# A change to a kernel

A Trainium2 kernel in Tile. Each change is traced through the code before it is run; then its result is given, and at the end why.

## The inputs

From the reference program:

~~~python
D_MODEL = 1024
BATCH = 1
SEQ = 256
DEPTH = 2
GRID_W = 64
CTX_LEN = 256
RW_HEADS = 6
RW_HEAD_DIM = 64
RW_WIDTH = 384
RW_DECAY_LORA = 64
RW_AAA_LORA = 64
RW_GATE_LORA = 128
RW_GN_EPS = 64e-5
S5_GROUPS = 16
S5_GROUP_CH = 16
S5_WIDTH = 256
S5_STATE = 64
S5_DT_MIN = 1e-3
S5_DT_MAX = 1e-1
ML_HEADS = 4
ML_HEAD_DIM = 96
ML_WIDTH = 384
ML_CHUNK = 64
ML_EPS = 1e-5
D_FF = 2816
N_BRANCH = 3
N_MOD = 9
LN_EPS = 1e-5
DEEPNORM_ALPHA = (2.0 * DEPTH) ** 0.25
DEEPNORM_BETA = (8.0 * DEPTH) ** -0.25
CONV_COLS = 3 * RW_WIDTH + 2 * ML_WIDTH
IN_SPLITS = (CONV_COLS, ML_WIDTH, ML_WIDTH, 4 * ML_HEADS, S5_WIDTH, RW_DECAY_LORA, RW_AAA_LORA, RW_GATE_LORA, N_BRANCH * D_MODEL)
IN_WIDTH = CONV_COLS + 2 * ML_WIDTH + 4 * ML_HEADS + S5_WIDTH + RW_DECAY_LORA + RW_AAA_LORA + RW_GATE_LORA + N_BRANCH * D_MODEL
kernel_name = 'hybrid_rwkv7_s5_mlstm_prefix_dit'
~~~

The reference program's inputs, by name, type and shape:

~~~text
x: float32 [1, 256, 1024]
c: float32 [1, 1024]
ctx: float32 [1, 256, 1024]
c_ctx: float32 [1024]
ada_w: float32 [2, 1024, 9216]
ada_b: float32 [2, 9216]
ln_g: float32 [2, 3, 1024]
ln_b: float32 [2, 3, 1024]
ffn_w_gate: float32 [2, 2, 1024, 2816]
ffn_w_up: float32 [2, 2, 1024, 2816]
ffn_w_down: float32 [2, 2, 2816, 1024]
w_in: float32 [2, 1024, 6288]
conv_w: float32 [2, 3, 3, 1920]
rw_w0: float32 [2, 2, 384]
rw_w_up: float32 [2, 2, 64, 384]
rw_a0: float32 [2, 2, 384]
rw_a_up: float32 [2, 2, 64, 384]
rw_g_up: float32 [2, 128, 384]
rw_k_k: float32 [2, 384]
rw_k_a: float32 [2, 384]
rw_r_k: float32 [2, 6, 64]
rw_gn_g: float32 [2, 384]
rw_gn_b: float32 [2, 384]
s5_a_re: float32 [2, 2, 16, 64]
s5_a_im: float32 [2, 2, 16, 64]
s5_log_dt: float32 [2, 2, 16]
s5_b_re: float32 [2, 2, 16, 64, 16]
s5_b_im: float32 [2, 2, 16, 64, 16]
s5_c_re: float32 [2, 2, 16, 16, 64]
s5_c_im: float32 [2, 2, 16, 16, 64]
s5_d: float32 [2, 256]
s5_glu_w: float32 [2, 256, 256]
s5_glu_b: float32 [2, 256]
ml_gate_b: float32 [2, 2, 2, 4]
ml_norm_g: float32 [2, 384]
up_rw: float32 [2, 384, 1024]
up_s5: float32 [2, 256, 1024]
up_ml: float32 [2, 384, 1024]
br_gate_b: float32 [2, 3072]
w_out: float32 [2, 1024, 1024]
~~~

## The kernel

This version passes the check below. Parts that the changes do not touch are left out, as marked.

~~~python
import numpy as np
import concourse.bass as bass
import concourse.tile as tile
from concourse import mybir
F32 = mybir.dt.float32
F32R = mybir.dt.float32r
AF = mybir.ActivationFunctionType
OP = mybir.AluOpType
AX = mybir.AxisListType.X
PSUM = bass.MemoryType.PSUM
DRAM = bass.MemoryType.DRAM
ALPHA = 4.0 ** 0.25
# ... lines 13 to 123 left out
class Net:
    def __init__(self, tc, I, out, dump=None):
        self.tc, self.nc, self.I, self.out = tc, tc.nc, I, out
# ... lines 127 to 139 left out
    def split(self, x, hi, lo, eng=None):
        nc = self.nc
        nc.scalar.activation(hi, x, AF.Copy)
# ... lines 143 to 174 left out
    def small(self, name="mx"):
        return self.pp.tile([128, 512], F32, name=name, tag="mx", bufs=self.pbufs[1])
    def prep(self, name):
        return self.pp.tile([128, 512], F32, name=name, tag="mp", bufs=self.pbufs[2])
# ... lines 179 to 197 left out
    def ada_first(self, pool, c):
# ... lines 199 to 207 left out
        ps = self.small("ada")
# ... lines 209 to 216 left out
        def rest():
            r = pool.tile([128, 512], F32, name="adar", tag="adar", bufs=1)
            nc.vector.tensor_copy(r, ps)
            pt = self.small("adat")
# ... lines 221 to 238 left out
    def pivot(self):
        nc = self.nc
        pm = self.small("piv")
# ... lines 242 to 265 left out
    def norm_stats(self, pool, v):
# ... lines 267 to 269 left out
        pb = self.small("lnb")
# ... lines 271 to 284 left out
    def norm_end(self, pool, l, j, v, nxt, stats):
        nc = self.nc
        V, A = nc.vector, nc.scalar
# ... lines 288 to 291 left out
        if nxt is None:
            for k in range(8):
                x = self.t[:, k, w]
                V.tensor_tensor(x, x, mean, op=OP.subtract)
                V.tensor_tensor(x, x, rstd, op=OP.mult)
# ... lines 297 to 308 left out
        for k in range(8):
            x = self.t[:, k, w]
            V.tensor_tensor(x, x, mean, op=OP.subtract)
            V.tensor_tensor(x, x, rstd, op=OP.mult)
# ... lines 313 to 330 left out
    def ffn(self, pool, l, j, vecs, gate, nxt, slots, ahead=None, rest=None):
        nc = self.nc
        tok = (256 * vecs[0], 512)
        both = len(vecs) == 2
# ... lines 335 to 337 left out
        def gate_up(f, W, r):
            a, b = r
            U = self.U(a, b)
            pg = self.dense("pg")
            self.mm3(pg[:, :b - a], W[0], U, K8)
            pu = self.dense("pu")
            self.mm3(pu[:, :b - a], W[1], U, K8)
            glu(f, r, pg, pu)
        def glu(f, r, pg, pu):
            a, b = r
            s = pool.tile([128, 512], F32, name="s", tag="tmp", bufs=3)
            nc.scalar.activation(s[:, a:b], pg[:, :b - a], AF.Silu)
# ... lines 350 to 362 left out
        for f0, f1 in ((0, 8), (8, 16), (16, 22)):
            f = f0
            if rest and f0 == 0:
                with self.pool("first") as ip:
                    then = self.ada_first(ip, 0)
                    W = [load(0)]
                    pp = [[self.dense(n) for n in ("pg", "pu")] for f in (0, 1)]
# ... lines 370 to 441 left out
    def s5_small(self, pool, l):
        nc, tt = self.nc, self.nc.vector.tensor_tensor
        ts = nc.vector.tensor_scalar
        T = lambda n: pool.tile([128, 16], F32, name=n, tag="s5" + n, bufs=1)
# ... lines 446 to 515 left out
    def s5_prep(self, pool, l, small, ada):
        ext = pool.tile([128, 2, 20, 32], F32, name="s5ext", tag="s5ext", bufs=1)
        self.nc.vector.memset(ext[:, :, 4:10], 0.0)
        ph, lb, lc, d8 = small
# ... lines 520 to 554 left out
    def s5_pair(self, pool, l, i, ph, lb, lc, d8, ext):
        nc = self.nc
        st = {}
        T = lambda n, shape: pool.tile(shape, F32, name=n, tag=n, bufs=1)
        v2 = lambda x: x.rearrange("p (d i) k -> p d i k", d=2)[:, :, i]
        def angles():
# ... lines 561 to 568 left out
            for r, (x, y, op) in enumerate(((0, 1, OP.subtract), (1, 0, OP.add))):
                nc.scalar.activation(t[:, r, :, 0:16], v2(ph[0][:, r]), AF.Copy)
# ... lines 571 to 573 left out
        def tables():
            t = T("s5tab", [128, 4, 2, 128])
            z = lambda x: x.rearrange("p (s c) -> p s c", s=2)
            for q, (r, f) in enumerate(((0, 1.0), (1, -1.0), (1, 1.0), (1, -1.0))):
                nc.scalar.activation(t[:, q, 0], st["e"][:, r, 0], AF.Copy, scale=f)
                nc.scalar.activation(z(t[:, q, 1]), z(st["e"][:, r, 1])[:, :, ::-1], AF.Copy, scale=f)
# ... lines 580 to 608 left out
        def turn():
            ps = self.small("s5s")
# ... lines 611 to 615 left out
            nc.scalar.activation(st["m"][:, 128:640], ps, AF.Copy)
        def within():
# ... lines 618 to 620 left out
            ps = self.small("s5k")
# ... lines 622 to 624 left out
            nc.scalar.activation(dg, ident[:, 96:128], AF.Copy, scale=d8[:, i:i + 1])
# ... lines 626 to 630 left out
            for s in range(4):
                for t in range(4):
                    q = 32 * (3 + s - t if t >= s else s - t)
                    nc.scalar.activation(st["m"][32 * s:32 * s + 32, 32 * t:32 * t + 32], ps[q:q + 32, 0:32] if t >= s else ps[q:q + 32, 32:64], AF.Copy)
# ... lines 635 to 654 left out
        A = self.nc.scalar
        e.tensor_scalar(x, x, PI_DN, -PI_DN, op0=OP.min, op1=OP.max)
        A.activation(sn, x, AF.Sin)
        A.activation(t, x, AF.Sin, scale=0.5)
# ... lines 659 to 692 left out
    def mixer(self, l, pool):
        nc = self.nc
        A, G = nc.scalar, nc.gpsimd
# ... lines 696 to 772 left out
        def take(i, ps, a, b):
            if i < 9:
                w = self.P("conv", 9, 9 * i)
                x = zp.tile([128, 512], F32, name="cz", tag="cz", bufs=3)
                A.activation(x[:, a:b], ps, AF.Copy)
                A.activation(z[i][:, a:b], ps, AF.Copy, scale=w[:, 4:5])
                self.conv(x, 128, w, z[i], range(a // 256, b // 256))
            elif i == 9:
                A.activation(wa[0][0:64, a:b], ps[0:64], AF.Tanh)
                A.activation(wa[1][64:128, a:b], ps[64:128], AF.Copy)
# ... lines 783 to 785 left out
            elif i < 13:
                for q in range(4):
                    for t in range(4):
                        o = us[32 * t:32 * t + 32, 4 * (i - 11) + q, a // 4:b // 4]
                        (nc.vector.tensor_copy if t == 3 else lambda o, x: A.activation(o, x, AF.Copy))(o, ps[32 * q:32 * q + 32, t::4])
            else:
                x = stage.tile([128, 512], F32, name="st", tag="st", bufs=2)
                A.activation(x[:, a:b], ps, AF.Copy)
                A.dma_start(zml[i - 13 if i < 19 else 6][:, a:b], x[:, a:b])
        with self.pool(f"ml{l}") as mp:
            with self.pool(f"s5w{l}") as sw:
                us = sw.tile([128, 8, 128], F32, name="s5us")
                W = [self.nextw(self.I["win"][l, i]) for i in (11, 12)]
                for v in range(2):
                    for i, w in zip((11, 12), W):
                        a, b = 256 * v, 256 * v + 256
                        take(i, self.win(l, i, a, b, w, self.prep if v else None), a, b)
# ... lines 803 to 806 left out
            for y in range(2):
                tts = range(2, 4) if last and y else range(4)
                for t2 in (tts[:2], tts[2:]):
# ... lines 810 to 822 left out
                    for t in t2:
                        x = stage.tile([128, 512], F32, name="st", tag="st", bufs=2)
                        if y == 0:
                            A.activation(x[:, :384], pv[t][:, :384], AF.Copy)
# ... lines 827 to 830 left out
            for i in range(8):
# ... lines 832 to 837 left out
                A.activation(o[:, a:], x[:, a:], AF.Copy, scale=w[:96, 4:5])
# ... lines 839 to 859 left out
        with self.pool(f"sb{l}", "right") as stage, self.pool(f"rw{l}") as rp:
            self.rp = rp
            if last:
                self.branches(rp, "am", 12, 256, 0)
# ... lines 864 to 869 left out
    def mlstm(self, l, pool, qk, zvo, pg, outs):
        nc = self.nc
        V, A, G, T = nc.vector, nc.scalar, nc.gpsimd, nc.tensor
        tt, ts = V.tensor_tensor, V.tensor_scalar
# ... lines 874 to 876 left out
        V.memset(vt[:, :, :, 96:97], 1.0)
# ... lines 878 to 882 left out
        for n in ("F", "a", "M", "bc", "iw"):
            rows[n] = pool.tile([R, 512], F32, name="g" + n)
            if n != "F":
                V.memset(rows[n], 0.0)
        F, a, M, bc, iw = rows.values()
        I, lf, m, em = a, F, bc, bc
        one = pool.tile([R, 256], F32, name="gone")
        V.memset(one, 1.0)
        V.memset(F, 0.0)
        bI = pool.tile([R, 1], F32, name="glbi")
        V.memset(bI, 0.0)
        for d in range(2):
            nc.sync.dma_start(F[32 * d:32 * d + 4, :], pg[32 * d:32 * d + 4, :])
            nc.sync.dma_start(I[32 * d:32 * d + 4, :], pg[64 + 32 * d:68 + 32 * d, :])
            nc.sync.dma_start(bI[32 * d:32 * d + 4], self.I["pm"][l][64 + 32 * d:68 + 32 * d, PM["glb"]:PM["glb"] + 1])
        A.activation(F, F, AF.Identity, bias=self.P("glb")[0:R])
        A.activation(I, I, AF.Identity, bias=bI)
        A.activation(M, F, AF.Abs)
        A.activation(M, M, AF.Exp, scale=-1.0)
        A.activation(M, M, AF.Ln, bias=self.cst[0:R, C_EPS + 2:C_EPS + 3])
        V.scalar_tensor_tensor(lf, F, 0.0, M, op0=OP.min, op1=OP.subtract)
        m0 = pool.tile([R, 4], F32, name="m0")
        V.memset(m0, 0.0)
# ... lines 906 to 909 left out
        for s in range(2):
            for d in range(2):
                V.tensor_tensor_scan(seq(bc, d, s), one[rd[d]], seq(lf, d, s), 0.0, op0=OP.mult, op1=OP.add)
        tt(a, I, bc, op=OP.subtract)
        for s in range(2):
            for d in range(2):
                V.tensor_tensor_scan(seq(M, d, s), seq(a, d, s), seq(a, d, s), m0[rd[d], s:s + 1], op0=OP.max, op1=OP.max)
# ... lines 917 to 921 left out
        A.activation(em, m, AF.Exp, scale=-1.0)
# ... lines 923 to 926 left out
        pc = self.small("pcol")
# ... lines 928 to 932 left out
        A.activation(col.rearrange("p a b c -> p (a b c)"), pc[:, :12 * R], AF.Copy)
        c0 = pool.tile([96, 2, 4, 97], F32, name="c0")
        kw = pool.tile([128, 2, 2, 4, 96], F32, name="kw", tag="kw")
        for st in range(2):
            pk = self.prep("pk")
# ... lines 938 to 942 left out
        for d in range(2):
            pc0 = self.small("pc0")
# ... lines 945 to 947 left out
            A.activation(c0[:, d].rearrange("p h c -> p (h c)"), pc0[:96, :388], AF.Copy)
        for s in outs:
            hs = pool.tile([128, 2, 4, 96], F32, name="hs", tag="hs", bufs=1)
            S = slice(256 * s, 256 * s + 256)
            for h in range(4):
                sc = self.small("sc")
# ... lines 954 to 957 left out
                for d in range(2):
                    r = 32 * d + h
                    mb = self.prep("mb")
# ... lines 961 to 971 left out
                po = self.small("po")
# ... lines 973 to 980 left out
                if s == 0:
                    A.activation(x, pr, AF.Copy)
                else:
                    pi = self.small("pi")
# ... lines 985 to 993 left out
                V.scalar_tensor_tensor(dn, col[:, 1, 2 * s:2 * s + 2, h:h + 33:32], 2.0, dn, op0=OP.mult, op1=OP.max)
                V.reciprocal(dn, dn)
                tt(x[:, :, :, 0:96], x[:, :, :, 0:96], dn.unsqueeze(3).to_broadcast([128, 2, 2, 96]), op=OP.mult)
                tt(hs[:, :, h, :], x[:, :, 0, 0:96], x[:, :, 1, 0:96], op=OP.add)
            V.scalar_tensor_tensor(hs.rearrange("p t h c -> p (t h c)"), ot[:, 2 * s:2 * s + 2, :].rearrange("p t c -> p (t c)"), 1.0,
# ... lines 999 to 1002 left out
            V.tensor_reduce(mu, h3, axis=AX, op=OP.add)
# ... lines 1004 to 1008 left out
            V.tensor_reduce(mu, sq, axis=AX, op=OP.add)
# ... lines 1010 to 1012 left out
            for ft in range(3):
                py = self.prep("pyt")
# ... lines 1015 to 1017 left out
                A.activation(y, py[:, :256], AF.Copy, scale=self.P("mlg", 1, ft))
                nc.gpsimd.dma_start(self.Y[2 + ft][:, S], y)
    def s5(self, l, pool, us, outs):
        nc = self.nc
        V, A, G, T = nc.vector, nc.scalar, nc.gpsimd, nc.tensor
        tt, ts = V.tensor_tensor, V.tensor_scalar
# ... lines 1024 to 1030 left out
        for i in range(8):
# ... lines 1032 to 1039 left out
            pv = self.prep("s5v")
# ... lines 1041 to 1050 left out
            for r in range(2):
                q = z[:, r, 128:192][:, ::-1]
                V.tensor_tensor_scan(q, mg(1, 64), q, 0.0, op0=OP.mult, op1=OP.add)
            for r in range(2):
                q = z[:, r, 0:128]
                V.tensor_tensor_scan(q, mg(0, 128), q, 0.0, op0=OP.mult, op1=OP.add)
            for r in range(2):
                q = z[:, r, 192:256][:, ::-1]
                V.tensor_tensor_scan(q, mg(1, 64), q, z[:, r, 128:129], op0=OP.mult, op1=OP.add)
# ... lines 1060 to 1063 left out
            py = self.small("s5y")
# ... lines 1065 to 1072 left out
            for t in range(4):
                A.activation(y[32 * (i % 4):32 * (i % 4) + 32, i // 4, a0 + t::4], py[32 * t:32 * t + 32, c0:128], AF.Copy)
# ... lines 1075 to 1079 left out
        for mt in range(2):
            pq = self.small("pglu")
# ... lines 1082 to 1090 left out
    def head_rsqrt(self, sq, col, op, g, ind):
        ps = self.prep("phs")
# ... lines 1093 to 1104 left out
    def rwkv(self, l, pool, z, wa, gd, outs, filler):
        nc = self.nc
        V, A, G, T = nc.vector, nc.scalar, nc.gpsimd, nc.tensor
        tt, ts = V.tensor_tensor, V.tensor_scalar
# ... lines 1109 to 1121 left out
        HP = [slice(0, 64), slice(64, 128)]
        QP = [[slice(64 * p + 32 * b, 64 * p + 32 * b + 32) for b in range(2)] for p in range(2)]
        Z = pool.tile([128, 6, 64], F32, name="zz", tag="zz", bufs=3)
        V.memset(Z, 0.0)
        E = [pool.tile([128, 4, 6, 64], F32, name=f"e{p}") for p in range(2)]
# ... lines 1127 to 1129 left out
        def keys(sp, s):
# ... lines 1131 to 1139 left out
            def scale():
                for f in range(3):
                    pn = self.prep("pn")
# ... lines 1143 to 1145 left out
        def gated(s, gq):
            gq = gq[:, :768].rearrange("p (f t) -> p f t", f=3)
            gup = self.P("gup", 384)
            for f in range(3):
                pgg = self.small("pgg")
                T.matmul(pgg[:, :256], gup[:, 128 * f:128 * f + 128], gd[:, 256 * s:256 * s + 256], start=True, stop=True)
                A.activation(gq[:, f], pgg[:, :256], AF.Copy, scale=0.5)
            return gq
        def normed(sp, s, y, gq, bon):
            sq = sp.tile([128, 3, 256], F32, name="ysq", tag="ysq", bufs=1)
            col = sp.tile([128, 12], F32, name="ycol", tag="ycol", bufs=len(outs))
            def means():
                for f in range(3):
                    A.activation(gq[:, f], gq[:, f], AF.Copy, scale=self.P("gng", 1, f))
                self.dump(f"rw_y{l}{s}", y)
                for f in range(3):
                    pm = self.small("pym")
# ... lines 1163 to 1167 left out
            def scale():
                for f in range(3):
                    pm = self.prep("pyr")
# ... lines 1171 to 1177 left out
        for s in range(2):
# ... lines 1179 to 1182 left out
            KR, BT, AM, bon = {}, {}, {}, []
# ... lines 1184 to 1192 left out
            with self.pool(f"rwp{l}{s}") as sp:
# ... lines 1194 to 1197 left out
                for x, y in zip(css, bks):
                    G.memset(x[:, :, 0:1], 1.0)
                    G.memset(y[HP[0], :, 0], 0.0)
# ... lines 1201 to 1206 left out
                def front(i):
                    d, f = divmod(i, 3)
                    pw = self.prep("pw")
                    pa = pw[:, 256:512]
                    T.matmul(pw[:, :256], lora[:, d, 128 * f:128 * f + 128], wa[0][:, S], start=True, stop=True)
                    T.matmul(pa, lora[:, d, 128 * f:128 * f + 128], wa[1][:, S], start=True, stop=True)
                    sg, av = X("sg"), X("av", 2)
                    A.activation(sg, fl(pw[:, :256], d), AF.Tanh, scale=0.5, bias=self.half[:, 24 + i:25 + i])
                    A.activation(av, fl(pa, d), AF.Tanh, scale=0.5, bias=self.half[:, 30 + i:31 + i])
                    tanhs[i] = sg, av
                def mid(i):
                    d, f = divmod(i, 3)
                    sg, av = tanhs[i]
                    ts(sg, sg, 0.5, 0.5, op0=OP.mult, op1=OP.add)
                    cs, e2, cx = X("cs", 2), X("e2"), css[i % 2]
                    V.tensor_tensor_scan(cs, seg, sg, 0.0, op0=OP.mult, op1=OP.add)
                    A.activation(e2, cs, AF.Exp, scale=CDEC, bias=cst[:, C_EPS + 3:C_EPS + 4])
                    A.activation(cx[:, :, 1:65], c4(cs), AF.Exp, scale=-CDEC)
                    if full and d == 0:
                        kd = pool.tile([128, 256], F32, name="bon", tag="bon", bufs=3 * len(outs))
                        bon.append(kd)
                    else:
                        kd = X("kd")
                    G.tensor_scalar(kd, av, ka[:, f:f + 1], ka1[:, f:f + 1], op0=OP.mult, op1=OP.add)
                    G.tensor_tensor(kd, kd, fl(K[f][:, S], d), op=OP.mult)
                    V.scalar_tensor_tensor(av, av, 1.0, fl(kn[:, f], d), op0=OP.add, op1=OP.mult)
                    kr = pool.tile([128, 4, 2, 64], F32, name="kr", tag="kr", bufs=6)
                    KR[d, f] = kr
                    bk = bks[i % 2]
                    tt(bk[:, :, 1], c4(av), c4(e2), op=OP.mult)
                    tt(kr[:, :, 0], c4(fl(kn[:, f], d)), cx[:, :, 0:64], op=OP.mult)
                    tt(bk[:, :, 2], c4(kd), c4(e2), op=OP.mult)
                    A.activation(bk[HP[1], :, 0], bk[HP[1], :, 2], AF.Copy)
                    if full:
                        G.tensor_tensor(kr[:, :, 1], c4(fl(R[f][:, S], d)), cx[:, :, 1:65], op=OP.mult)
                    A.activation(WC[:, :, i], cx[:, :, 64], AF.Copy)
                    if full and d:
                        G.tensor_tensor(bon[f], bon[f], fl(kd, d), op=OP.add)
                        G.tensor_tensor(bon[f], bon[f], R[f][:, S], op=OP.mult)
                def back(i):
                    d, f = divmod(i, 3)
                    bk, kr = bks[i % 2], KR[d, f]
                    bt = pool.tile([128, 2, 4, 64], F32, name="btm", tag="btm", bufs=6)
                    BT[d, f] = bt
                    pA = [self.prep("pA") for p in range(2)]
                    by = [bk[:, :, 1 - p:3 - p].rearrange("p c a t -> p c (a t)") for p in range(2)]
                    k3 = kr.rearrange("p c a t -> p c (a t)")
                    for c in range(4):
                        for p in range(2):
                            T.matmul(pA[p][:, 128 * c:128 * c + w], by[p][HP[p], c], k3[HP[p], c, :w], start=True, stop=True)
                    for p in range(2):
                        am = pool.tile([128, 4, 128], F32, name="am", tag="am", bufs=12)
                        AM[d, f, p] = am
                        tt(am[:, :, :w], pA[p].rearrange("p (c t) -> p c t", c=4)[:, :, :w], mask[:, :, :w], op=OP.mult)
                        u = 12 * d + 4 * f
                        for b in range(2):
                            q = QP[p][b]
                            nc.sync.dma_start(nt[q, u:u + 4, :], am[q, :, 32 * b:32 * b + 32])
                    pt = self.prep("pt")
                    for c in range(4):
                        for p in range(2):
                            T.matmul(pt[:, 256 * p + 64 * c:256 * p + 64 * c + 64], by[p][:, c], ident[:, HP[p]], start=True, stop=True)
                    A.activation(bt.rearrange("p a c t -> p (a c t)"), pt, AF.Copy)
                def values(i):
                    d, f = divmod(i, 3)
                    v = VV[f][:, S]
                    if d:
                        v = pool.tile([128, 256], F32, name="vrev", tag="vrev", bufs=1)
                        A.activation(v, VV[f][:, S][:, ::-1], AF.Copy)
                    pv = self.small("pvt")
                    for c in range(4):
                        for p in range(2):
                            T.matmul(pv[HP[1 - p], 64 * c:64 * c + 64], v[HP[p], 64 * c:64 * c + 64], ident[HP[p], HP[p]],
                                     start=True, stop=True)
                    for p in range(2):
                        A.activation(E[p][HP[1 - p], :, i, :], pv[HP[1 - p], :256].rearrange("p (c t) -> p c t", c=4), AF.Copy)
                front(0)
                mid(0)
                front(1)
                for i in range(6):
                    if i < 5:
                        mid(i + 1)
                    if i < 4:
                        front(i + 2)
                    filler(fill["unit"])
                    back(i)
                    values(i)
                xp.__exit__(None, None, None)
            with self.pool(f"rws{l}{s}", "right") as sp:
                Q = lambda n, t=None: sp.tile([128, 32, 32], F32, name=n, tag=t or n)
                F = lambda x: x.rearrange("p a b -> p (a b)")
                lt, xs, xd = Q("lt"), Q("xs"), Q("xd")
                G.memset(xs, 0.0)
                G.memset(F(xs)[:, 0:1024:33], 1.0)
                V.transpose(lt, nt.rearrange("p u t -> p t u"))
                parts = (("sola", 0, SOLVE), ("solb", SOLVE, 31))
                for t in range(31):
                    n = 31 - t
                    filler(fill["step"])
                    work = []
                    for k, c0, c1 in parts:
                        most = max((31 - i) * (min(c1, i + 1) - c0) for i in range(31))
                        c1 = min(c1, t + 1)
                        if c1 > c0:
                            m = c1 - c0
                            x = sp.tile([128, most], F32, name=k, tag=k, bufs=1)[:, :n * m]
                            work.append((c0, c1, m, x.rearrange("p (n m) -> p n m", n=n)))
                    for c0, c1, m, x in work:
                        tt(x, lt[:, t + 1:32, t:t + 1].to_broadcast([128, n, m]), xs[:, t:t + 1, c0:c1].to_broadcast([128, n, m]), op=OP.mult)
                    for c0, c1, m, x in work:
                        tt(xs[:, t + 1:32, c0:c1], xs[:, t + 1:32, c0:c1], x, op=OP.subtract)
                    if t == 8 and full:
                        gq = gated(s, pool.tile([128, 1024], F32, name="gq", tag="nt", bufs=1))
                yd = Q("yd", "lt")
                V.transpose(xd, xs.rearrange("p t j -> p j t"))
                V.transpose(F(yd), F(xs))
                zs = sp.tile([128, 24, 32], F32, name="zs", tag="zs")
                filler(fill["inv"])
                def copy(g, out, x, f=1.0):
                    if g:
                        ts(out, x, f, None, op0=OP.mult)
                    else:
                        A.activation(out, x, AF.Copy, scale=f)
                def diagonal(p, b):
                    copy(b, yf[QP[p][b], :, 32 * b:32 * b + 32], yd[QP[p][b], :, 0:24].rearrange("p t u -> p u t"))
                for g in range(2):
                    pz = self.small("pzz")
                    for n in range(12):
                        u = 12 * g + n
                        for p in range(2):
                            T.matmul(pz[QP[p][1], 32 * n:32 * n + 32], AM[g, n // 4, p][QP[p][0], n % 4, 32:64], xd[QP[p][0], :, u],
                                     start=True, stop=True)
                    for p in range(2):
                        copy(g, zs[QP[p][1], 12 * g:12 * g + 12, :].rearrange("p u t -> p (u t)"), pz[QP[p][1], :384])
                    diagonal(0, g)
                filler(fill["inv"])
                for g in range(2):
                    pz = self.small("pzy")
                    for n in range(12):
                        u = 12 * g + n
                        for p in range(2):
                            T.matmul(pz[QP[p][0], 32 * n:32 * n + 32], zs[QP[p][1], u, :], yd[QP[p][1], :, u], start=True, stop=True)
                    diagonal(1, g)
                    for p in range(2):
                        copy(g, yf[QP[p][0], 12 * g:12 * g + 12, 32:64], pz[QP[p][0], :384].rearrange("p (u t) -> p u t", t=32), -1.0)
            with self.pool(f"rwc{l}{s}", "right") as sp:
                todo = []
                if s == 0:
                    kn, todo = keys(sp, 1)
                elif first:
                    todo = normed(sp, 0, yk, gated(0, sp.tile([128, 768], F32, name="gqk")), first)
                if full:
                    ys = sp.tile([128, 2, 3, 256], F32, name="ysm")
                    y = sp.tile([128, 3, 256], F32, name="yn") if s else yk
                    def bonus(f):
                        pb = self.small("pbon")
                        T.matmul(pb[:, :256], brk[:, f], bon[f], start=True, stop=True)
                        tt(bon[f], VV[f][:, S], pb[:, :256], op=OP.mult)
                        V.scalar_tensor_tensor(bon[f], bon[f], self.P("gnb", 1, f), gq[:, f], op0=OP.add, op1=OP.mult)
                D2 = lambda x: x.rearrange("p i t -> p (i t)")
                PAIRS = [(i, p) for i in range(6) for p in range(2)]
                G64 = lambda x, i: x[:, 64 * (i % 3):64 * (i % 3) + 64]
                def values_part(c):
# ... lines 1370 to 1387 stand in the diff
                    for i, p in PAIRS:
                        T.matmul(py[HP[p], 64 * i:64 * i + 64], Z[HP[p], i, :], KR[i // 3, i % 3][HP[p], c, 1, :], start=i == 0, stop=False)
                    return py
                def rows_part(c, py):
                    for i, p in PAIRS:
                        T.matmul(py[HP[p], 64 * i:64 * i + 64], E[p][:, c, i, :], AM[i // 3, i % 3, p][:, c, 64:128], start=False, stop=i == 5)
                    p4 = py[:, :384].rearrange("p (d f t) -> p d f t", d=2, f=3)
                    A.activation(ys[:, 0, :, 64 * c:64 * c + 64], p4[:, 0], AF.Copy)
                    A.activation(ys[:, 1, :, 192 - 64 * c:256 - 64 * c][:, :, ::-1], p4[:, 1], AF.Copy)
                I3 = [slice(0, 3), slice(3, 6)]
                pg = None
# ... lines 1399 to 1406 stand in the diff
                        V.tensor_copy(gs[:, 192:], pG[1][:, :192])
                        pu = [self.small("pU"), self.prep("pU")]
                        for i, p in PAIRS:
                            T.matmul(pu[p][HP[p], 64 * i:64 * i + 64], yf[HP[p], 4 * i + c, :], gs[HP[p], 64 * i:64 * i + 64], start=True, stop=True)
                        if full:
                            py = state_part(c, Z)
                        if c < 3:
                            pg = values_part(c + 1)
                        filler(fill["u"])
                        A.activation(D2(E[0][HP[0], c]), pu[0][HP[0], :384], AF.Copy, scale=-1.0)
                        ts(D2(E[1][HP[1], c]), pu[1][HP[1], :384], -1.0, None, op0=OP.mult)
                        if more:
                            pz = self.small("pZ")
                            for i, p in PAIRS:
                                T.matmul(pz[HP[p], 64 * i:64 * i + 64], BT[i // 3, i % 3][:, p, c, :], E[p][:, c, i, :], start=True, stop=True)
                        if full:
                            rows_part(c, py)
                        if more:
                            Zn = pool.tile([128, 6, 64], F32, name="zz", tag="zz", bufs=3)
                            for g in range(2):
                                tt(D2(zt[:, I3[g]]), pz[:, 192 * g:192 * g + 192], D2(Z[:, I3[g]]), op=OP.add)
                                tt(Zn[:, I3[g]], zt[:, I3[g]], WC[:, c, I3[g]].unsqueeze(2).to_broadcast([128, 3, 64]), op=OP.mult)
                            Z = Zn
                        filler(fill["z"])
                    if c and full:
                        bonus(c - 1)
                    if c and todo:
                        todo.pop(0)()
                if s == 0:
                    self.dump(f"rw_z{l}", Z)
                if not full:
                    continue
                tt(y, ys[:, 0], ys[:, 1], op=OP.add)
                if s == 0:
                    first = bon
                    continue
                for f in normed(sp, 1, y, gq, bon):
                    f()
                    filler(fill["yn"])
                filler(1000)
                if s == 1 and 0 in outs:
                    self.new_u()
                    self.branches(pool, "am", 12, 0, 0)
                for v, y in ((1, y),) if l else ((0, yk), (1, y)):
                    w = slice(0, 256) if l else slice(256 * v, 256 * v + 256)
                    for f in range(3):
                        self.split(y[:, f], self.uh[:, f, w], self.ul[:, f, w])
                    self.dump(f"yk{l}{v}", y)
    def branches(self, pool, tag, bufs, a, o):
        for k in range(3, 8):
            x = pool.tile([128, 512 - a], F32, name="ystg", tag=tag, bufs=bufs)
            self.nc.sync.dma_start(x, self.Y[k - 3][:, a:])
            w = slice(o, o + 512 - a)
            self.split(x, self.uh[:, k, w], self.ul[:, k, w])
    def merge(self, l, pool, vecs, nxt, ahead):
        nc = self.nc
        a, b = 256 * vecs[0], 512
        n = b - a
        for k in (0, 4):
            nc.sync.dma_start(self.t[:, k:k + 4, a:b], self.res[k:k + 4, :, a:b].rearrange("k p t -> p k t"))
        for k in range(8):
            self.residual(self.t[:, k, a:b], self.ga, k)
        U = self.U(*((0, 256) if len(vecs) == 1 else (0, 512)))
        ym = []
        for m in range(8):
            one = len(vecs) == 1
            wu = self.weights(self.I["up"][l, m][:, :3 if one else 8, :].rearrange("p k c -> p (k c)"), (3 if one else 8, 128))
            acc = pool.tile([128, 512], F32, name="macc", tag="macc", bufs=2)
            for q, (k0, k1) in enumerate(UP[:1] if one else UP):
                sg = pool.tile([128, 512], F32, name="msg", tag="msg", bufs=3)
                nc.sync.dma_start(sg[:, a:b], self.gates[8 * q + m][:, a:b])
                pu = self.dense("pup")
                self.mm3(pu[:, :n], wu, U, [(k, k) for k in range(k0, k1)])
                o = acc if q == 0 else sg
                nc.vector.scalar_tensor_tensor(o[:, a:b], sg[:, a:b], 1.0, pu[:, :n], op0=OP.add, op1=OP.mult)
                if q:
                    nc.vector.tensor_tensor(acc[:, a:b], acc[:, a:b], sg[:, a:b], op=OP.add)
            if one:
                nc.vector.tensor_tensor(acc[:, a:b], acc[:, a:b], self.um[:, m], op=OP.add)
            h = pool.tile([128, 512], F32R, name=f"mh{m}")
# ... lines 1487 to 1509 left out
    def run(self):
        tc, nc = self.tc, self.nc
        self.ada_done = {(0, o) for o in range(16)}
        with self.pool("wb", "right") as self.wb, self.pool("const") as cp, self.pool("u") as self.up_, tc.tile_pool(name="dram", bufs=1, space=DRAM) as self.dp:
# ... lines 1514 to 1523 left out
            for l in range(2):
# ... lines 1525 to 1527 left out
                with self.pool(f"fs{l}") as sp, self.pool(f"fa{l}") as fp:
                    small = []
                    gp = self.pool(f"fg{l}")
                    def rest():
# ... lines 1532 to 1538 left out
                        self.s5_prep(p, l, small, ada)
                    def early():
                        small.extend(self.s5_small(sp, l))
# ... lines 1542 to 1588 left out
    def bias_means(self, pool):
# ... lines 1590 to 1594 left out
        pl = self.small("lb")
# ... lines 1596 to 1602 left out
    I = {k[3:-5]: nc.dram_tensor(k, v.shape, mybir.dt.from_np(v.dtype), kind="ExternalInput").ap() for k, v in arrays.items()}
# ... lines 1604 to 1609 left out
~~~

## The check

Each version is built for the chip and then run in the instruction-level simulator with its race detector on. The run must end, and the outputs must be finite and agree with the reference within bounds. A version can fail by a data race, a semaphore race, a deadlock, NaN or inf, wrong values, a read of memory that it has not written, or a refusal by the build. The simulator fills memory that was never written with NaN and refuses most reads of bytes that still belong to an earlier tile. Tile gives a tile its slot at its first write; tiles of one tag take their slots in the order in which the code first writes them, while other ready work may be reordered; a deadlock over slots is found when the kernel is built. The race detector takes semaphore waits and drains, with what follows from them, as order. Queue order serves between TensorE's matmuls and transposes, except in the row-tile case below; on another engine it does not order a compute instruction's write after an earlier compute instruction's read, whatever the distance. It also counts as data races, when nothing orders them, two engines on one PSUM bank and 32-partition quadrant, reads included; two matmuls from different row tiles of one tiling mode into one bank and quadrant; and two Pool instructions in which different Q7 cores both read or both write the same 16 partitions, the cores being counted from each operand's start partition. A wait on an engine's compute instruction covers its earlier compute instructions. Most reads of SBUF or PSUM bytes last written under another tensor's name are refused, padding included.

## Change 1, to the kernel above

~~~diff
--- before.py
+++ after.py
@@ -1370,18 +1370,7 @@
                     pg = [self.small("pG"), self.prep("pG")]
                     for i, p in PAIRS:
                         T.matmul(G64(pg[i // 3], i)[HP[p]], AM[i // 3, i % 3, p][HP[1 - p], c, 0:64], E[p][HP[1 - p], c, i, :],
-                                 start=i % 3 == 0, stop=i % 3 == 2 and c == 0)
-                    return pg
-                def first_part():
-                    if s == 0:
-                        return values_part(0)
-                    pg = [self.small("pG"), self.prep("pG")]
-                    for p in range(2):
-                        V.tensor_copy(E[p][HP[p], 0], Z[HP[p]])
-                    for i, p in PAIRS:
-                        am = AM[i // 3, i % 3, p]
-                        A.activation(am[HP[p], 0, 0:64], KR[i // 3, i % 3][HP[p], 0, 0, :], AF.Copy)
-                        T.matmul(G64(pg[i // 3], i)[HP[p]], am[:, 0, 0:64], E[p][:, 0, i, :], start=True, stop=True)
+                                 start=i % 3 == 0, stop=i % 3 == 2 and c == 0 and s == 0)
                     return pg
                 def state_part(c, Z):
                     py = self.prep("pY")
@@ -1399,8 +1388,8 @@
                 for c in range(4):
                     more = s == 0 or c < 3
                     with self.tc.manual_schedule(engines={mybir.EngineType.PE}):
-                        pG = pg or first_part()
-                        for i, p in PAIRS if c else ():
+                        pG = pg or values_part(0)
+                        for i, p in PAIRS if c or s else ():
                             T.matmul(G64(pG[i // 3], i)[HP[p]], KR[i // 3, i % 3][HP[p], c, 0, :], Z[HP[p], i, :], start=False, stop=i % 3 == 2)
                         filler(fill["g"])
                         A.activation(gs[:, :192], pG[0][:, :192], AF.Copy)
~~~

### Trace

1. The diff, hunk by hunk.
- Hunk 1a: the `stop` flag of the matmuls in `values_part` gains `and s == 0`. It touches PSUM tiles `pG` (tags `mx` and `mp`).
- Hunk 1b: `first_part` is removed, with its `V.tensor_copy` into `E[p][HP[p], 0]`, its `A.activation` into `am[HP[p], 0, 0:64]` and its 128-row matmuls.
- Hunk 2: `pG = pg or values_part(0)`. The state matmuls (`KR` against `Z`) now also run at c = 0 when s = 1.

2. Which trips change.
- s = 0, c = 0: the old `first_part` returned `values_part(0)`. The new `stop` is `i % 3 == 2 and True and True`, and `c or s` is 0, so the state loop is empty as before.
- c = 1..3, either s: `c == 0` is false, so `stop` stays False, and the state loop runs as before.
- Only s = 1, c = 0 differs.

3. Arithmetic at s = 1, c = 0.
- Old: `am[HP[p], 0, 0:64]` held the `KR` slice and `E[p][HP[p], 0]` held `Z[HP[p]]`. The 128-row product was `AM[HP[1-p]]^T E[p][HP[1-p]] + KR[HP[p]]^T Z[HP[p]]`.
- New: `values_part(0)` gives the first term and the state matmul adds the second. The sum is the same up to rounding.
- `AM[..][HP[1-p], 0, 0:64]` is written by `tt(am[:, :, :w], ...)` in `back`. `E[p][HP[1 - p], :, i, :]` is written in `values`. `kr[:, :, 0]` is written in `mid`. `Z` is the last `Zn` of s = 0, written because `more` is true for all four trips there.
- Every new read has a writer under its own name.

4. Accumulation bits. Does a later `start` clear the bits a state matmul needs?
- The order in `PAIRS` is (0,0), (0,1), (1,0), (1,1) and so on. For bank `pg[0]`: (0,0) starts, writing partitions 0..63, columns 0..63; (0,1) starts, writing partitions 64..127.
- The Trainium skill, "PSUM — Partial Sum Buffer", states that a start clears the bits of the whole bank only on the quadrants written. So (0,0) clears quadrants 0 and 1, and (0,1) clears quadrants 2 and 3.
- i = 1 and 2 have no start, find clear bits at columns 64..127 and 128..191, overwrite, and set them. `pg[1]` repeats this with i = 3, 4, 5.
- The state matmuls, `start=False`, meet set bits on columns 0..191 of all quadrants and add.
- No start falls between the two loops on these banks, so the sums form correctly. The same page says the last flag has no effect on hardware. The new `stop` term leaves the group open until `stop=i % 3 == 2` of the state loop.

5. What else consumed the removed writes?
- `E[p][HP[p], c]` is written at each trip by `A.activation(D2(E[0][HP[0], c]), ...)` and `ts(D2(E[1][HP[1], c]), ...)`, ahead of the `pZ` matmuls and `rows_part`, which read `E[p][:, c, i, :]`. The copy of `Z` was overwritten there anyway.
- `am[HP[p], 0, 0:64]`: `rows_part` reads columns 64:128 only. The `nt` DMA and the `pzz` matmuls read this region in earlier phases, before the removed overwrite. `branches(pool, "am", ...)` takes new tiles.
- No reader loses its data.

6. PSUM slots. The old path took `small("pG")` and `prep("pG")` once at this point. `values_part(0)` takes the same two, in the same place, so slot order under `mx` and `mp` is unchanged and no new slot cycle arises.

7. Row tiles of the new neighbours on TensorE. The Trainium skill, "TensorE: Matmul & The Clock Gate", states that the row position of a matmul follows the start partition of its SBUF operands and the column position follows the output's start partition. All these matmuls have 64 rows and 64 output partitions, so they share one tiling mode.

| Matmul | Operand partitions | Row tile | Output partitions | Quadrants |
|---|---|---|---|---|
| values, p = 0 | `HP[1]` | 64 | `HP[0]` | 0, 1 |
| values, p = 1 | `HP[0]` | 0 | `HP[1]` | 2, 3 |
| state, p = 0 | `HP[0]` | 0 | `HP[0]` | 0, 1 |
| state, p = 1 | `HP[1]` | 64 | `HP[1]` | 2, 3 |

- Within either loop, different row tiles write different quadrants.
- Across the loops, `pG[0]` quadrants 0 and 1 receive values (2,0) from row tile 64 and then state (0,0) from row tile 0. Both write one bank and one quadrant, from different row tiles, in one mode.
- The check counts that as a data race unless a wait orders the pair, and queue order does not serve across row tiles.

8. What orders this pair on the trips that already had it (c = 1..3)? Take c = 1.
- `pg = values_part(c + 1)` is issued in trip 0, before the `pZ` matmuls.
- `tt(D2(zt[:, I3[g]]), pz[...], ...)` on VectorE waits for the `pZ` matmuls, and a wait on an engine's compute instruction covers its earlier compute instructions, `values_part(1)` included.
- `tt(Zn[...], zt[...], ...)` follows from `zt`, and the state matmuls of trip 1 read `Z = Zn`, so TensorE waits on VectorE.
- That chain of semaphores places the values matmuls before the state matmuls. Trips 2 and 3 have the same chain through the previous trip's `pZ`, with `more` true for c < 3.

9. Does such a chain exist at s = 1, c = 0?
- The twelve values matmuls and the twelve state matmuls are adjacent in program order, inside `manual_schedule(engines={PE})`, with `filler(fill["g"])` only after them.
- The state matmul reads `KR` from `mid`, in the `rwp` phase, and `Z` from the last trip of s = 0. Both producers precede `values_part(0)` and depend on none of its matmuls. Any wait for them says nothing about completion of values (2,0).
- The first reader of `pG` on another engine, `A.activation(gs[:, :192], pG[0][:, :192], AF.Copy)`, comes after both loops.
- Tile gives two TensorE instructions on one tile queue order only, so the dependency through `pG` yields no semaphore.
- The removed `first_part` avoided the pair: one 128-row matmul per (i, p), all at row position 0.
- No printed line orders values (2,0) before state (0,0) on `pG[0]`, and the same holds for (5,p) against (3,p) on `pG[1]`.

10. Remaining places.
- Operand legality: both operands of each matmul start at the same partition, 0 or 64, and outputs are 64 fp32 columns inside one bank.
- Space: SBUF and PSUM use do not grow.
- Removed waits: TensorE waiting for the VectorE and ScalarE copies. They ordered the fused matmuls after those copies; later accesses to `E` and `am` are tracked on their own tiles.
- The definitions of `w`, `full` and `filler` are left out. The pair in step 9 runs at s = 1 whatever their values.

11. Weighing. Values, written-bits, initialisation and slots close in steps 3 to 6, so the build should succeed and the arithmetic is equivalent. One fault stands: at layer 0, s = 1, c = 0, state matmul (0,0) from row tile 0 writes `pG[0]` quadrants 0 and 1 after values matmuls from row tile 64, with only queue order between them. It does not depend on timing, since no wait exists on any schedule the printed lines give. The forecast is a data race reported on the `pG` bank.

Verdict before the run: it fails with a data race (chance of passing: 7 in 100).

### Result

The version failed with a data race.

~~~text
PsumBankConflict: PSUM bank conflict (core 0): PE WRITE(pG_9096) and the earlier PE WRITE(pG_9096) both use PSUM bank 5, partitions 0-31, and nothing orders them: the earlier instruction is PE instruction #4034 and engine PE is only synchronized with PE instructions through #4027. PSUM collision: two Tensor Engine matmuls from different row tiles (stationary operands at SBUF partitions 64 and 0, tiling mode 64x64) write the same PSUM bank quadrant (partitions 0-63 and 0-63) without ordering. The PE array runs different row tiles of one tiling mode concurrently; on trn2 this is NRT error 1004 (PSUM_COLLISION) at 4 or more fp32 columns per matmul and silently wrong sums at 1-2 columns.
Prior Instruction I-9102 :  PE Matmult out=[dt.float32@pG_9096_set+128:[[512, 64], [1, 64]]] in=[dt.float32@e0_6728_set+98432:[[1536, 64], [1, 64]], dt.float32@am_8405_set+32768:[[512, 64], [1, 64]]] start_tensor_calc=False stop_tensor_calc=False tile_size=(64, 64) tile_position=(64, 0) 
Current Instruction I-9110 :  PE Matmult out=[dt.float32@pG_9096_set:[[512, 64], [1, 64]]] in=[dt.float32@zz_8148_set:[[384, 64], [1, 64]], dt.float32@kr_8217_set:[[512, 64], [1, 64]]] start_tensor_calc=False stop_tensor_calc=False tile_size=(64, 64) tile_position=(0, 0) 
~~~

## Trying a fix

Steps 7 and 9 found this: I-9102 is a values matmul (row tile 64), I-9110 state matmul (0,0) (row tile 0), both in `pG_9096`, bank 5, with PE synchronized only through #4027, before #4034. At that trip the state product needs its own banks, added at evacuation.

~~~diff
--- before.py
+++ after.py
@@ -1371,5 +1371,5 @@
                     for i, p in PAIRS:
                         T.matmul(G64(pg[i // 3], i)[HP[p]], AM[i // 3, i % 3, p][HP[1 - p], c, 0:64], E[p][HP[1 - p], c, i, :],
-                                 start=i % 3 == 0, stop=i % 3 == 2 and c == 0 and s == 0)
+                                 start=i % 3 == 0, stop=i % 3 == 2 and c == 0)
                     return pg
                 def state_part(c, Z):
@@ -1390,9 +1390,13 @@
                     with self.tc.manual_schedule(engines={mybir.EngineType.PE}):
                         pG = pg or values_part(0)
+                        pS = pG if c or s == 0 else [self.small("pS"), self.prep("pS")]
                         for i, p in PAIRS if c or s else ():
-                            T.matmul(G64(pG[i // 3], i)[HP[p]], KR[i // 3, i % 3][HP[p], c, 0, :], Z[HP[p], i, :], start=False, stop=i % 3 == 2)
+                            T.matmul(G64(pS[i // 3], i)[HP[p]], KR[i // 3, i % 3][HP[p], c, 0, :], Z[HP[p], i, :], start=c == 0 and i % 3 == 0, stop=i % 3 == 2)
                         filler(fill["g"])
                         A.activation(gs[:, :192], pG[0][:, :192], AF.Copy)
                         V.tensor_copy(gs[:, 192:], pG[1][:, :192])
+                        if pS is not pG:
+                            tt(gs[:, :192], gs[:, :192], pS[0][:, :192], op=OP.add)
+                            tt(gs[:, 192:], gs[:, 192:], pS[1][:, :192], op=OP.add)
                         pu = [self.small("pU"), self.prep("pU")]
                         for i, p in PAIRS:
~~~

At s = 1, c = 0 each bank and quadrant now receives one row tile only; starts at i = 0 and 3 set up the new groups, and VectorE adds one PSUM input per instruction. The risk is slots: two `mx` and two `mp` tiles live together across `filler(fill["g"])`, whose body is left out. The later trips already need two of each tag, and the copies that free `pG` do not depend on the filler, so passing is likely. Chance of passing: 85 in 100.

The patched version passed the check.

The run confirms that `pS` passes the build, the race detector and the output bounds. The forecast on slots rested on the values of `self.pbufs` and the body of `filler`, both left out; the build shows that no deadlock over slots arises, not that two tiles of each tag are held during the filler's work. The version was not run on a chip. The patch cures the fault: at s = 1, c = 0 values and state products no longer share a bank, and the same edit covers `pG[1]`. It gives up their accumulation in PSUM at that trip, for two more tiles and two VectorE additions.

## Why change 1 failed

The rule that decides the case is in the message and in the Trainium skill, "PSUM — Partial Sum Buffer", which agree: different row tiles of one tiling mode must not write one bank and quadrant at once, and software must synchronise them.

Before the change, `first_part` left no such pair at this trip, since its fused 128-row matmuls all used row position 0.

On a chip an overlap of these 64-column writes gives error 1004; whether they overlap with seven matmuls between them is not run.

The trace in hindsight. Step 9 decided it, on the table of step 7: it named values (2,0) against state (0,0) on `pG[0]`, the pair in the message.

Step 9 rested on builder behaviour, "queue order only"; the message confirms that nothing had synchronised TensorE with the values matmul. Step 10 assumed past left-out lines that the pair runs; the message confirms it. "At layer 0" in step 11 is likely, but the message names no layer.

The second pair, (5,p) against (3,p) on `pG[1]`, was not reported; the patched version separates it too and shows no race there. It keeps the flags of the state loop at c = 1..3 but starts new groups at s = 1, c = 0, so its outputs do not test step 4's claim that the state matmuls add onto the values there. They do support the sum of two 64-row products in step 3 and the reads in step 5, in the simulator.

To carry over. When a change makes matmuls of fewer than 128 rows write one PSUM bank, whether or not they accumulate, list the tiling mode, operand start partition and output quadrants of each. Where row tiles of one mode differ on one bank and quadrant, find the order by semaphore waits or drains between them on every trip, above all the first, which has no previous trip to supply it; where there is none, add a wait or an explicit drain, give each row tile its own bank, or put the matmuls on one row tile, as `first_part` did.
